# A change to a kernel

A Trainium2 kernel in Tile. Each change is traced through the code before it is run; then its result is given, and at the end why.

## The inputs

From the reference program:

~~~python
D_MODEL = 2048
BATCH = 1
SEQ = 256
DEPTH = 1
GDN_HEADS = 8
GDN_HEAD_DIM = 128
GDN_WIDTH = GDN_HEADS * GDN_HEAD_DIM
GDN_CONV = 4
GDN_CHUNK = 64
MOBA_HEADS = 8
MOBA_HEAD_DIM = 128
MOBA_WIDTH = MOBA_HEADS * MOBA_HEAD_DIM
MOBA_BLOCK = 256
MOBA_TOPK = 3
MOBA_QBLOCK = 64
ROPE_THETA = 500000.0
ROPE_DIM = MOBA_HEAD_DIM // 4
D_FF = 5632
FFN_CONV = 3
NORM_EPS = 1e-6
NEG_INF = -1e30
IN_SPLITS = (3 * GDN_WIDTH, GDN_HEADS, GDN_HEADS, GDN_WIDTH, 3 * MOBA_WIDTH, D_MODEL, D_MODEL)
IN_DIM = sum(IN_SPLITS)
MIX_WIDTH = D_MODEL
POOL_WIDTH = MIX_WIDTH // 2
RWKV_WIDTH = MIX_WIDTH - POOL_WIDTH
POOL_WINDOWS = (2, 4, 8, 16)
N_POOL_GROUPS = len(POOL_WINDOWS)
POOL_GROUP = POOL_WIDTH // N_POOL_GROUPS
HEAD_SIZE = 64
N_RWKV_HEADS = RWKV_WIDTH // HEAD_SIZE
D_DECAY_LORA = 64
D_AAA_LORA = 64
D_MV_LORA = 32
D_GATE_LORA = 160
D_FF_2 = 4 * D_MODEL
D_PLE = 256
GN_EPS = 64e-5
SHIFT_WIDTH = 3 * RWKV_WIDTH + D_DECAY_LORA + D_AAA_LORA + D_GATE_LORA
def setup_inputs(seed=0):
    out = dict(first_inputs(seed))
    for name, value in second_inputs(seed + 1).items():
        if name != "x":
            out[name + "_2"] = value
    return out
def setup_inputs(seed=0):
    import zlib
    import numpy as np
    out = dict(_drawn_inputs(seed))
    spreads = {}
    factors = {'ln1': 3.78,
     'gdn_norm': 6.972,
     'ln2': 3.351,
     'ffn_conv_bias': 6.657,
     'attn_norm_2': 3.914,
     'k_k_2': 59.2,
     'k_a_2': 3.153,
     'gn_g_2': 60.472,
     'gn_b_2': 63.992,
     'mlp_norm_2': 12.21,
     'ple_norm_2': 200.0,
     'final_norm_2': 21.348,
     'pool_scale_2': 3.318,
     'p_2': 8.0,
     'w_ple_gate_2': 8.0,
     'w_ple_proj_2': 8.0}
    for name, (base, spread) in spreads.items():
        noise = np.random.default_rng([zlib.crc32(name.encode()), seed]).standard_normal(out[name].shape)
        drawn = base * np.exp(spread * noise) if base else spread * noise
        out[name] = jnp.asarray(drawn.astype(out[name].dtype))
    for name, factor in factors.items():
        out[name] = (out[name] * factor).astype(out[name].dtype)
    return out
~~~

## The kernel

This version passes the check below. Parts that the changes do not touch are left out, as marked.

~~~python
import math
from contextlib import ExitStack
import numpy as np
import concourse.bass as bass
import concourse.tile as tile
from concourse import mybir
from concourse._compat import with_exitstack
F32 = mybir.dt.float32
F32R = mybir.dt.float32r
I32 = mybir.dt.int32
AF = mybir.ActivationFunctionType
ALU = mybir.AluOpType
AX = mybir.AxisListType
T = 256
D = 2048
KT = 16
KC = 2
NEG = -1e30
WINDOWS = (2, 4, 8, 16)
def _const_tables():
    p = np.arange(128)[:, None]
    f = np.arange(128)[None, :]
    t0, t1, t2 = [], [], []
    def add(tables, name, a):
        for t in tables:
            t.append((name, np.broadcast_to(a, (128, a.shape[1])).astype(np.float32)))
# ... lines 27 to 37 left out
    add([t1], "freq", np.tile(inv, 8)[:, None])
    add([t1], "sgn", np.tile(np.repeat([-1.0, 1.0], 16), 4)[:, None])
# ... lines 40 to 51 left out
        out.append((np.ascontiguousarray(np.concatenate([a for _, a in tab], axis=1)), cols))
    return out
CONSTS = _const_tables()
_t0 = float(np.float32(np.round(2 * math.pi * 2 ** 6) / 2 ** 6))
_t1 = float(np.round((2 * math.pi - _t0) * 2 ** 20) / 2 ** 20)
TWO_PI = (_t0, _t1, float(np.float32(2 * math.pi - _t0 - _t1)))
PI_LO = 3.1415925
PARAMS = [
# ... lines 60 to 64 left out
PROW, NROW = {}, []
for _i, _ps in enumerate(PARAMS):
    _o = 0
    for _n, _r in _ps:
        PROW[_n] = (_i, _o)
        _o += _r
    NROW.append(_o)
NPT = [-(-r // 128) for r in NROW]
def lockstep(gens):
    gens = list(gens)
    while gens:
        gens = [g for g in gens if next(g, gens) is not gens]
def flat(ap):
    names = " ".join(f"a{i}" for i in range(len(ap.shape)))
    return ap.rearrange(f"{names} -> ({names})")
@with_exitstack
def two_blocks_kernel(ctx: ExitStack, tc: tile.TileContext, I: dict, out: bass.AP, dbg=None):
    nc = tc.nc
    dbg = dbg or {}
    cpool = ctx.enter_context(tc.tile_pool(name="cpool", bufs=1))
    wraw = ctx.enter_context(tc.tile_pool(name="wraw", bufs=3))
    whi = ctx.enter_context(tc.tile_pool(name="whi", bufs=3))
    wlo = ctx.enter_context(tc.tile_pool(name="wlo", bufs=3))
    tmp = ctx.enter_context(tc.tile_pool(name="tmp", bufs=2))
    dram = ctx.enter_context(tc.tile_pool(name="dram", bufs=1, space=bass.MemoryType.DRAM))
    phase = ExitStack()
    quad = phase.enter_context(tc.tile_pool(name="quad", bufs=1))
    pp = ctx.enter_context(tc.tile_pool(name="pp", bufs=2, space=bass.MemoryType.PSUM))
    ps = ctx.enter_context(tc.tile_pool(name="ps", bufs=4, space=bass.MemoryType.PSUM))
    act, mm = nc.scalar.activation, nc.tensor.matmul
    tt, stt, ts = nc.vector.tensor_tensor, nc.vector.scalar_tensor_tensor, nc.vector.tensor_scalar
    tabs = {}
    def load_consts(i, pool, queue):
        a, cols = CONSTS[i]
        t = pool.tile([128, a.shape[1]], F32, tag=f"C{i}", name=f"C{i}", bufs=1)
        queue.dma_start(t, I[f"consts{i}"])
        for name, (o, w) in cols.items():
            tabs[name] = t[:, o:o + w]
    PT = [(quad, cpool)[i].tile([128, NPT[i] * 128], F32, tag=f"PT{i}", name=f"PT{i}") for i in range(2)]
    x = cpool.tile([128, KT, T], F32, tag="x", name="x")
    def c(name, lo=0, hi=128):
        return tabs[name][lo:hi]
    load_consts(0, cpool, nc.sync)
    ident, one = c("ident"), c("one")
    def prm(name, i, lo=0, hi=128, n=1):
        t, o = PROW[name]
        return PT[t][lo:hi, o + i:o + i + n]
    cnt = [0]
    def nm(s):
        cnt[0] += 1
        return f"{s}_{cnt[0]}"
    def Q(i, dt=F32, shape=(128, 4, T), name="q"):
        return quad.tile(list(shape), dt, tag=f"Q{i}", name=nm(name))
    def tm(tag, F, dt=F32, bufs=2, p=128, pool=None):
        shape = [p] + (list(F) if isinstance(F, (tuple, list)) else [F])
        return (pool or tmp).tile(shape, dt, tag=tag, name=nm(tag), bufs=bufs)
    def wk(tag, F, dt=F32, bufs=2, p=128):
        return tm(tag, F, dt, bufs, p, quad)
    def psum(F=512, p=128):
        shape = [p] + (list(F) if isinstance(F, (tuple, list)) else [F])
        return ps.tile(shape, F32, tag="ps", name=nm("ps"))
    def dump(name, ap):
        if name in dbg:
            nc.sync.dma_start(dbg[name], ap)
    xtok = [[Q(4 * i + q, shape=(128, 512), name="xtok") for q in range(4)] for i in range(2)]
    stq = [Q(8 + i, shape=(128, NPT[i], 128), name="stage") for i in range(2)]
    def load_param(name, rows, queue):
        t, o = PROW[name]
        src = flat(I[name])
        full = src.shape[0] // 128
        r = 0
        while r < full:
            g = o + r
            n = min(full - r, 128 - g % 128)
            queue.dma_start(stq[t][g % 128:g % 128 + n, g // 128],
                            src[r * 128:(r + n) * 128].rearrange("(a b) -> a b", b=128))
            r += n
        rem = src.shape[0] - full * 128
        if rem:
            g = o + full
            queue.dma_start(stq[t][g % 128:g % 128 + 1, g // 128, :rem], src[full * 128:].rearrange("(a b) -> a b", a=1))
    def place_params(t, i, n):
        pt = psum()
        nc.tensor.transpose(pt[:, :n], stq[t][:n, i], ident[:n, :n])
        act(PT[t][:, i * 128:i * 128 + n], pt[:, :n], AF.Copy)
    def other_params():
        t, o = PROW["mu_shift_2"]
        nc.gpsimd.memset(stq[1][:, (o + 26) // 128], 0.0)
        for ps_ in PARAMS:
            for name, rows in ps_:
                if name != "gdn_conv":
                    load_param(name, rows, nc.sync)
        for t in range(2):
            for i in range(NPT[t]):
                place_params(t, i, min(128, NROW[t] - 128 * i))
    ln_rows = tm("nacc", (2, T), bufs=1)[:16, 0, :128]
    nc.scalar.dma_start(ln_rows, I["ln1"].rearrange("o (a b) -> (o a) b", b=128))
    for q in range(4):
        for i in range(2):
            nc.sync.dma_start(xtok[i][q], I["x"][0, i * 128:(i + 1) * 128, q * 512:(q + 1) * 512])
    load_consts(1, quad, nc.scalar)
    load_param("gdn_conv", 96, nc.scalar)
    def rsqrt(dst, src, t):
        ts(out=t.bitcast(I32), in0=src.bitcast(I32), scalar1=1, scalar2=None, op0=ALU.logical_shift_right)
        ts(out=dst.bitcast(I32), in0=t.bitcast(I32), scalar1=-1, scalar2=0x5F3759DF, op0=ALU.mult, op1=ALU.add)
        for f in (3.0, 12.0, 768.0):
            tt(out=t, in0=dst, in1=dst, op=ALU.mult)
            tt(out=t, in0=t, in1=src, op=ALU.mult)
            stt(dst, t, -f, dst, ALU.add, ALU.mult)
        ts(out=dst, in0=dst, scalar1=-1.0 / 8192, scalar2=None, op0=ALU.mult)
    def tiny(shape):
        return tm("tiny", shape, bufs=8)
    def spread(col):
        p2 = psum()
        for i in range(2):
            mm(p2[:, i * 128:(i + 1) * 128], col[:, i:i + 1].to_broadcast([128, 128]), ident, start=(i == 0), stop=True,
               skip_group_check=True)
        rb = tm("rstd", T)
        act(rb, p2[:, :T], AF.Copy)
        return rb
    class Norm:
        def __init__(self, w, w2=None):
            self.w, self.w2 = w, w2
            self.h = cpool.tile([128, KT, T], F32R, tag="xh", name=nm("xh"))
            self.l = cpool.tile([128, KT, T], F32R, tag="xl", name=nm("xl"))
            self.acc = tm("nacc", (2, T), bufs=1)
        def square(self, j, k, add, **kw):
            if k == 0:
                act(self.acc[:, j], x[:, k], AF.Square, **kw)
            else:
                sq = tm("nsq", T, bufs=2)
                act(sq, x[:, k], AF.Square, **kw)
                add(out=self.acc[:, j], in0=self.acc[:, j], in1=sq, op=ALU.add)
        def split(self, k):
            s, w = x[:, k], self.w(k)
            act(self.h[:, k], s, AF.Identity, scale=w)
            stt(self.l[:, k], s, w, self.h[:, k].bitcast(F32), ALU.mult, ALU.subtract)
        def squares(self, k):
            self.square(0, k, nc.gpsimd.tensor_tensor)
            if self.w2 is not None:
                self.square(1, k, tt, scale=self.w2(k))
        def tile(self, k):
            self.split(k)
            self.squares(k)
        def mean(self, j):
            p = psum()
            for i in range(2):
                mm(p[:, i:i + 1], self.acc[:, j, i * 128:(i + 1) * 128], one, start=(i == 0), stop=True,
                   skip_group_check=True)
            m = tiny(2)
            ts(out=m, in0=p[:, :2], scalar1=1.0 / D, scalar2=None, op0=ALU.mult)
            return m
        def finish(self):
            m, r = self.mean(0), tiny(2)
            ts(out=m, in0=m, scalar1=1e-6, scalar2=None, op0=ALU.add)
            rsqrt(r, m, tiny(2))
            return r
        def ops(self):
            return [(self.h[:, k], self.l[:, k]) for k in range(KT)]
    def load_w(W, k0, nk, c0, ncol):
        r = wraw.tile([128, nk, ncol], F32, tag="raw", name=nm("raw"))
        nc.sync.dma_start(r, W[k0 * 128:(k0 + nk) * 128, c0:c0 + ncol].rearrange("(t p) c -> p t c", p=128))
        h = whi.tile([128, nk, ncol], F32R, tag="hi", name=nm("hi"))
        act(h, r, AF.Copy)
        l = wlo.tile([128, nk, ncol], F32R, tag="lo", name=nm("lo"))
        tt(out=l, in0=r, in1=h.bitcast(F32), op=ALU.subtract)
        return h, l
    def group(W, k0, ops, c0, widths, evac):
        nk = len(ops)
        P = pp.tile([128, 4, T], F32, tag="pp", name=nm("pp"))
        ncol = sum(widths)
        kn = max(KC, min(16, 1024 // ncol // 2 * 2))
        for kc in range(0, nk, kn):
            n = min(kn, nk - kc)
            h, l = load_w(W, k0 + kc, n, c0, ncol)
            for j in range(n):
                k = kc + j
                xh, xl = ops[k]
                o = 0
                for m, w in enumerate(widths):
                    first = k == 0 and (m % 2 == 0 or widths[m - 1] < w)
                    last = k == nk - 1
                    mm(P[:w, m], h[:, j, o:o + w], xh, start=first, stop=False, skip_group_check=True)
                    mm(P[:w, m], h[:, j, o:o + w], xl, start=False, stop=False, skip_group_check=True)
                    mm(P[:w, m], l[:, j, o:o + w], xh, start=False, stop=last, skip_group_check=True)
                    o += w
        for m, w in enumerate(widths):
            evac(m, P[:w, m])
    F4 = (128,) * 4
    def split(hi, lo, src):
        act(hi, src, AF.Copy)
        tt(out=lo, in0=src, in1=hi.bitcast(F32), op=ALU.subtract)
    pt = psum()
    nc.tensor.transpose(pt[:, :16], ln_rows, ident[:16, :16])
    ln1 = tm("fa", KT, bufs=1)
    nc.vector.tensor_copy(ln1, pt[:, :16])
    n1 = Norm(lambda k: ln1[:, k:k + 1])
    for k in range(KT):
        if k % 2 == 0:
            p = psum((2, T))
        for i in range(2):
            nc.tensor.transpose(p[:, k % 2, i * 128:(i + 1) * 128], xtok[i][k // 4][:, k % 4 * 128:k % 4 * 128 + 128], ident)
        if k % 2 == 1:
            nc.vector.tensor_copy(x[:, k - 1:k + 1], p)
            n1.split(k - 1)
            n1.split(k)
    for k in range(KT):
        n1.squares(k)
    r1 = spread(n1.finish())
    place_params(0, 0, 96)
    w_in = I["w_in"][0]
    xs = n1.ops()
    def conv_silu(dst, p, f):
        pad = tm("pad", T + 16)
        nc.gpsimd.memset(pad[:, :3], 0.0)
        tt(out=pad[:, 3:T + 3], in0=p, in1=r1, op=ALU.mult)
        a = tm("cva", T, bufs=3)
        act(a, pad[:, 3:T + 3], AF.Identity, scale=prm("gdn_conv", 72 + f))
        for j in range(3):
            stt(a, pad[:, j:j + T], prm("gdn_conv", 24 * j + f), a, ALU.mult, ALU.add)
        act(dst, a.rearrange("p (a b) -> p a b", a=2), AF.Silu)
    LO, HI = slice(0, 64), slice(64, 128)
    kq, vv = {}, {}
    def gdn_proj(half):
        kq[half] = [Q(3 * half + j, shape=(128, 2, 2, 2, 128), name="gdkq") for j in range(2)]
        vv[half] = Q(3 * half + 2, name="gdv")
        for j, part in enumerate("qkv"):
            f0 = 8 * j + 4 * half
            def ev(m, p):
                if part == "v":
                    dst = vv[half][:, m].rearrange("p (a b) -> p a b", a=2)
                else:
                    dst = kq[half][m // 2][:, m % 2, :, 1 - j]
                conv_silu(dst, p, f0 + m)
            group(w_in, 0, xs, f0 * 128, F4, ev)
    zs = {}
    def z_proj(half):
        dst = Q(6 + half, name="zs")
        zs[half] = dst
        def ev(m, p):
            t = tm("cva", T, bufs=3)
            tt(out=t, in0=p, in1=r1, op=ALU.mult)
            act(dst[:, m], t, AF.Silu)
        group(w_in, 0, xs, 3088 + half * 512, F4, ev)
    oah = [Q(8 + i, F32R, name="oah") for i in range(2)]
    oal = [Q(10 + i, F32R, name="oal") for i in range(2)]
    G = wk("G", (8, 2, 8), bufs=1)
    beta, gc, eg, kds, nbe, g, t0, t1 = (G[:, i] for i in range(8))
    def gdn_gates():
        ab = tm("cva", T, bufs=3)[:16]
        group(w_in, 0, xs, 3072, (16,), lambda m, p: tt(out=ab, in0=p, in1=r1[:16], op=ALU.mult))
        hp = tm("hp", (2, 8), bufs=1)
        nc.gpsimd.dma_start(hp[:, 0], I["gdn_a_log"][0:1, :].to_broadcast([128, 8]))
        nc.gpsimd.dma_start(hp[:, 1], I["gdn_dt_bias"][0:1, :].to_broadcast([128, 8]))
        abt = tm("abt", (2, 16), bufs=1)
        p = psum()
        for i in range(2):
            nc.tensor.transpose(p[:, i * 16:(i + 1) * 16], ab[:, i * 128:(i + 1) * 128], ident[:16, :16])
        nc.vector.tensor_copy(abt, p[:, :32].rearrange("p (a b) -> p a b", a=2))
        act(t0, abt[:, :, 0:8], AF.Exp, scale=-1.0)
        ts(out=t0, in0=t0, scalar1=1.0, scalar2=None, op0=ALU.add)
        nc.vector.reciprocal(beta, t0)
        y = tm("y8", (2, 8), bufs=1)
        tt(out=y, in0=abt[:, :, 8:16], in1=hp[:, 1:2].to_broadcast([128, 2, 8]), op=ALU.add)
        ts(out=t0, in0=y, scalar1=0.0, scalar2=None, op0=ALU.max)
        stt(t1, t0, -2.0, y, ALU.mult, ALU.add)
        act(t1, t1, AF.Exp)
        sa = tm("sa8", (2, 8), bufs=1)
        s2 = tm("s28", (2, 8), bufs=1)
        ts(out=s2, in0=t1, scalar1=2.0, scalar2=None, op0=ALU.add)
        nc.vector.reciprocal(s2, s2)
        tt(out=sa, in0=t1, in1=s2, op=ALU.mult)
        tt(out=s2, in0=sa, in1=sa, op=ALU.mult)
        ts(out=t1, in0=s2, scalar1=2.0 / 17, scalar2=2.0 / 15, op0=ALU.mult, op1=ALU.add)
        for d in (13, 11, 9, 7, 5, 3, 1):
            tt(out=t1, in0=t1, in1=s2, op=ALU.mult)
            ts(out=t1, in0=t1, scalar1=2.0 / d, scalar2=None, op0=ALU.add)
        tt(out=t1, in0=t1, in1=sa, op=ALU.mult)
        tt(out=t0, in0=t0, in1=t1, op=ALU.add)
        ea = tm("ea8", 8, bufs=1)
        act(ea, hp[:, 0], AF.Exp)
        for i in range(2):
            stt(g[:, i], t0[:, i], -1.0, ea, ALU.mult, ALU.mult)
        p = psum()
        mm(p[:, 0:16], c("upper"), g, start=True, stop=True)
        mm(p[:, 16:32], c("ones"), g, start=False, stop=True, skip_group_check=True)
        nc.vector.tensor_copy(gc, p[:, 0:16].rearrange("p (a b) -> p a b", a=2))
        act(eg, gc, AF.Exp)
        tt(out=kds, in0=p[:, 16:32].rearrange("p (a b) -> p a b", a=2), in1=gc, op=ALU.subtract)
        act(kds, kds, AF.Exp)
        stt(nbe, beta, -1.0, eg, ALU.mult, ALU.mult)
    def gdn_scales(half):
        p = psum()
        for m in range(4):
            sq = wk("E", (2, 2, 128), bufs=1)
            act(sq, kq[half][m // 2][:, m % 2], AF.Square)
            for i in range(2):
# ... lines 362 to 366 left out
        ts(out=n, in0=p[:, :16].rearrange("p (a b c) -> p a b c", a=2, b=2), scalar1=1e-6, scalar2=None, op0=ALU.add)
        F = tm("gsc", (6, 2, 4))
        rsqrt(F[:, 0:2], n, tiny((2, 2, 4)))
        rk, rq, bk, kdr, nber, egq = (F[:, i] for i in range(6))
        ts(out=rq, in0=rq, scalar1=128 ** -0.5, scalar2=None, op0=ALU.mult)
        tt(out=bk, in0=beta[:, :, hs], in1=rk, op=ALU.mult)
        tt(out=kdr, in0=kds[:, :, hs], in1=rk, op=ALU.mult)
        tt(out=nber, in0=nbe[:, :, hs], in1=rk, op=ALU.mult)
        tt(out=egq, in0=eg[:, :, hs], in1=rq, op=ALU.mult)
# ... lines 376 to 392 left out
        tt(out=mg, in0=ga.unsqueeze(2).to_broadcast([128, 2, 2, 128]), in1=pb, op=ALU.mult)
# ... lines 394 to 399 left out
        pt = psum((4, 128))
# ... lines 401 to 409 left out
    def gdn_post(h, scales, pre):
        half, m = divmod(h, 4)
        rk, rq, bk, kdr, nber, egq = scales
        KQ = kq[half][m // 2][:, m % 2]
# ... lines 414 to 424 left out
        ot = wk("e", (2, 128))
# ... lines 426 to 439 left out
        tt(out=ot[:, 1], in0=pv[:, 1], in1=qs, op=ALU.add)
# ... lines 441 to 445 left out
        ts(out=so, in0=so, scalar1=1.0 / 128, scalar2=1e-6, op0=ALU.mult, op1=ALU.add)
# ... lines 447 to 451 left out
        pt = psum()
# ... lines 453 to 459 left out
    def gdn_half(half):
        sc = gdn_scales(half)
        pre = [gdn_pre(4 * half + m, sc) for m in range(4)]
        Z = inverse16([p[0][:, 0] for p in pre], 2)
        lockstep(gdn_inverse(pre[m:m + 2], Z[:, m:m + 2]) for m in (0, 2))
        for m in (0, 2):
            lockstep(gdn_post(4 * half + m + i, sc, pre[m + i]) for i in range(2))
    def inverse16(At, n):
# ... lines 468 to 470 left out
        s1 = dram.tile([nh * n, 8 * step], F32, tag="s1", name=nm("s1"), bufs=2)
        s2 = dram.tile([2, npart, 256], F32, tag="s2", name=nm("s2"), bufs=2)
        U, Y = (wk(t, T)[:npart].rearrange("p (a b) -> p a b", a=16) for t in ("Ei", "Ei"))
# ... lines 474 to 478 left out
        for t in range(1, 16):
            w = wk("ivp", (16, 16))[:npart, :t, :t]
            tt(out=w, in0=Y[:, :t, :t], in1=U[:, :t, t:t + 1].rearrange("p a b -> p b a").to_broadcast([npart, t, t]),
               op=ALU.mult)
            nc.vector.tensor_reduce(Y[:, :t, t], w, axis=AX.X, op=ALU.add, negate=True)
        nc.sync.dma_start(s2[1], Y.rearrange("p a b -> p (a b)"))
        nc.gpsimd.tensor_copy(U, Y.rearrange("p a b -> p b a"))
        nc.sync.dma_start(s2[0], U.rearrange("p a b -> p (a b)"))
        Z = wk("Z", (nh, n, 2, 16), bufs=1)
        for j in range(2):
            s = s2[j]
            nc.sync.dma_start(Z[:, :, :, j].rearrange("p a b c -> p (a b) c"), bass.AP(tensor=s.tensor, offset=s.offset,
                                                     ap=[[16, 128], [2048, nh * n], [1, 16]]))
        return Z
    def inverse64(At, Z, tag, first=()):
        n = len(At)
        X = wk(tag, (n, 2, 64))
        nc.gpsimd.tensor_tensor(out=X.rearrange("p n j (b t) -> p (n j) b t", t=16),
                                in0=Z.rearrange("p n j t -> p (n j) t").unsqueeze(2).to_broadcast([128, 2 * n, 4, 16]),
                                in1=c("bm16").rearrange("p (b t) -> p b t", t=16).unsqueeze(1)
                                .to_broadcast([128, 2 * n, 4, 16]), op=ALU.mult)
        yield
        for w in (16, 32):
# ... lines 502 to 505 left out
            P = wk("ivp", (n, 64))
            tt(out=P, in0=pq, in1=c(f"lv{w}").unsqueeze(1).to_broadcast([128, n, 64]), op=ALU.mult)
            yield
            pd = psum((n, 2, 64))
            for i in range(n):
                for s in (LO, HI):
                    mm(pd[s, i, 1], P[s, i], X[s, i, 1], start=(i == 0), stop=True, skip_group_check=True)
                    if w == 16 or s in first:
                        mm(pd[s, i, 0], X[s, i, 1], P[s, i], start=False, stop=True, skip_group_check=True)
            if w == 32:
                return X, pd
            tt(out=X, in0=X, in1=pd, op=ALU.subtract)
            yield
    def gdn_inverse(pre, Z):
        At = [p[0][:, 0, i] for p in pre for i in range(2)]
        X, pd = yield from inverse64(At, Z.rearrange("p h n j t -> p (h n) j t"), "X", (LO,))
        tt(out=X[LO, :, 0], in0=X[LO, :, 0], in1=pd[LO, :, 0], op=ALU.subtract)
        for s in (LO, HI):
            for h in range(2):
                o = slice(2 * h, 2 * h + 2)
                tt(out=pre[h][0][s, 0, :, s], in0=X[s, o, 1], in1=pd[s, o, 1], op=ALU.subtract)
        yield
        pq = psum((4, 64))
        for i in range(4):
            mm(pq[HI, i], At[i][LO, HI], X[LO, i, 0], start=(i == 0), stop=True, skip_group_check=True)
        P = wk("ivp", (4, 64))
        act(P[HI], pq[HI], AF.Copy)
        yield
        pd = psum((4, 64))
        for i in range(4):
            mm(pd[LO, i], P[HI, i], At[i][HI, HI], start=(i == 0), stop=True, skip_group_check=True)
        for h in range(2):
            act(pre[h][0][LO, 0, :, HI], pd[LO, 2 * h:2 * h + 2], AF.Copy, scale=-1.0)
        yield
    rope = tm("nacc", (2, T), bufs=1)[:32]
    posi = tm("nsq", T, dt=I32, bufs=2)[:32]
    nc.gpsimd.dma_start(posi, I["positions"][0:1, :].to_broadcast([32, T]))
    ang = tm("cva", T, bufs=3)[:32]
    nc.vector.tensor_copy(ang, posi)
    ts(out=ang, in0=ang, scalar1=c("freq", 0, 32), scalar2=None, op0=ALU.mult)
    for j, shift in ((0, 0.25), (1, 0.0)):
        n = tm("cva", T, bufs=3)[:32]
        ts(out=n, in0=ang, scalar1=1.0 / (2 * math.pi), scalar2=shift, op0=ALU.mult, op1=ALU.add)
        ts(out=n, in0=n, scalar1=12582912.0, scalar2=None, op0=ALU.add)
        ts(out=n, in0=n, scalar1=12582912.0, scalar2=None, op0=ALU.subtract)
        r = rope[:, j]
        stt(r, n, -TWO_PI[0], ang, ALU.mult, ALU.add)
        for part in TWO_PI[1:]:
            stt(r, n, -part, r, ALU.mult, ALU.add)
        if j == 0:
            ts(out=r, in0=r, scalar1=math.pi / 2, scalar2=None, op0=ALU.add)
        ts(out=r, in0=r, scalar1=PI_LO, scalar2=-PI_LO, op0=ALU.min, op1=ALU.max)
        act(r, r, AF.Sin)
    ts(out=rope[:, 1], in0=rope[:, 1], scalar1=c("sgn", 0, 32), scalar2=None, op0=ALU.mult)
    def rotate(d):
        sh = tm("cva", T, bufs=3)[:32]
        nc.vector.stream_shuffle(sh, d, [(i + 16) % 32 for i in range(32)])
        nc.gpsimd.tensor_tensor(out=d, in0=d, in1=rope[:, 0], op=ALU.mult)
        nc.gpsimd.tensor_tensor(out=sh, in0=sh, in1=rope[:, 1], op=ALU.mult)
        nc.gpsimd.tensor_tensor(out=d, in0=d, in1=sh, op=ALU.add)
    qb = {}
    def attn_proj(half):
        qb[half] = [Q((12, 0)[half] + j, name="qb") for j in range(3)]
        for j in range(3):
            dst = qb[half][j]
            def ev(m, p):
                tt(out=dst[:, m], in0=p, in1=r1, op=ALU.mult)
                if j < 2:
                    rotate(dst[:32, m])
            group(w_in, 0, xs, 4112 + 1024 * j + 512 * half, F4, ev)
    obh, obl = {}, {}
    def attn_head(h):
# ... lines 578 to 585 left out
        s = wk("A", (4, 128))
        tt(out=s[:, 0:4:2], in0=p[:, 0:4:2], in1=c("amask").unsqueeze(1).to_broadcast([128, 2, 128]), op=ALU.add)
        act(s[:, 1], p[:, 1], AF.Copy)
        mx, sm = tiny(2), tiny(2)
        rng = ((0, 0, 1), (1, 1, 3))
        for i, a, b in rng:
            nc.vector.tensor_reduce(mx[:, i:i + 1], s[:, a:b], axis=AX.XY, op=ALU.max)
        ts(out=mx, in0=mx, scalar1=-(128 ** -0.5), scalar2=None, op0=ALU.mult)
        for i, a, b in rng:
            act(s[:, a:b], s[:, a:b], AF.Exp, scale=128 ** -0.5, bias=mx[:, i:i + 1], accum_out=sm[:, i:i + 1])
        nc.vector.reciprocal(sm, sm)
        for i, a, b in rng:
            ts(out=s[:, a:b], in0=s[:, a:b], scalar1=sm[:, i:i + 1], scalar2=None, op0=ALU.mult)
        pt, pv = psum((4, 128)), psum((4, 128))
        for j in range(3):
            nc.tensor.transpose(pt[:, j], s[:, j], ident)
        for i in range(2):
            nc.tensor.transpose(pv[:, i], v[:, i * 128:(i + 1) * 128], ident)
        pT, vT = wk("X", (3, 128)), wk("ivp", (2, 128))
        nc.vector.tensor_copy(pT, pt[:, :3])
        act(vT, pv[:, :2], AF.Copy)
        po = psum()
        mm(po[:, :128], vT[:, 0], pT[:, 0], start=True, stop=True)
        mm(po[:, 128:T], vT[:, 0], pT[:, 1], start=False, stop=False, skip_group_check=True)
        mm(po[:, 128:T], vT[:, 1], pT[:, 2], start=False, stop=True, skip_group_check=True)
        split(obh[half][:, m], obl[half][:, m], po[:, :T])
    gdn_proj(0)
    gdn_gates()
    other_params()
    z_proj(0)
    gdn_half(0)
    gdn_proj(1)
    z_proj(1)
    gdn_half(1)
    attn_proj(0)
    for h in range(4):
        attn_head(h)
    attn_proj(1)
    for h in range(4, 8):
        attn_head(h)
    sg = {}
    def gate(col, j):
        dst = sg[j] = Q(7, name="sg")
        def ev(m, p):
            t = tm("cva", T, bufs=3)
            tt(out=t, in0=p, in1=r1, op=ALU.mult)
            act(dst[:, m], t, AF.Sigmoid)
        group(w_in, 0, xs, col + 512 * j, F4, ev)
    def pairs(hs, ls):
        return [(h[:, m], l[:, m]) for h, l in zip(hs, ls) for m in range(4)]
    mg, mh, ml = {}, {}, {}
    oab = pairs(oah, oal)
    for j in range(4):
        gate(7184, j)
        mg[j] = Q((12, 13, 14, 15)[j], name="mg")
        group(I["w_branch_a"][0], 0, oab, 512 * j, F4,
              lambda m, p: tt(out=mg[j][:, m], in0=p, in1=sg[j][:, m], op=ALU.mult))
    obb = pairs([obh[i] for i in range(2)], [obl[i] for i in range(2)])
    for j in range(4):
        gate(9232, j)
        mh[j] = Q((8, 9, 10, 11)[j], F32R, name="mh")
        def ev(m, p):
            if m == 0:
                ml[j] = Q((0, 1, 2, 3)[j], F32R, name="ml")
            t = tm("cva", T, bufs=3)
            tt(out=t, in0=p, in1=sg[j][:, m], op=ALU.mult)
            tt(out=t, in0=t, in1=mg[j][:, m], op=ALU.add)
            split(mh[j][:, m], ml[j][:, m], t)
        group(I["w_branch_b"][0], 0, obb, 512 * j, F4, ev)
    def residual(W, k0, ops, norm=None, each=None):
        for j in range(4):
            def ev(m, p):
                k = 4 * j + m
                tt(out=x[:, k], in0=x[:, k], in1=p, op=ALU.add)
                if norm is not None:
                    norm.tile(k)
            group(W, k0, ops, 512 * j, F4, ev)
    n2 = Norm(lambda k: prm("ln2", k))
    residual(I["w_out"][0], 0, pairs([mh[j] for j in range(4)], [ml[j] for j in range(4)]), n2)
    r2 = spread(n2.finish())
    for k in range(KT):
        dump(f"x1_{k}", x[:, k])
    RING = ((4, 5), (6, 7), (12, 13), (14, 15), (8, 9), (10, 11), (0, 1))
    w_up, w_down = I["w_up"][0], I["w_down"][0]
    hid = {}
    xs = n2.ops()
    def conv3(p, f):
        pad = tm("pad", T + 16)
        nc.gpsimd.memset(pad[:, :2], 0.0)
        tt(out=pad[:, 2:T + 2], in0=p, in1=r2, op=ALU.mult)
        a = tm("cva", T, bufs=3)
        act(a, pad[:, 2:T + 2], AF.Identity, scale=prm("ffn_conv", 176 + f), bias=prm("ffn_conv_bias", f))
        for j in range(2):
            stt(a, pad[:, j:j + T], prm("ffn_conv", 88 * j + f), a, ALU.mult, ALU.add)
        return a
    def up1(i):
        sgq = Q(2 + i % 2, name="sgq")
        group(w_up, 0, xs, 512 * i, F4, lambda m, p: act(sgq[:, m], conv3(p, 4 * i + m), AF.Silu))
        hh, hl = (Q(s, F32R, name="hid") for s in RING[i % 7])
        hid[i] = (hh, hl)
        def ev(m, p):
            a = conv3(p, 44 + 4 * i + m)
            tt(out=a, in0=a, in1=sgq[:, m], op=ALU.mult)
            split(hh[:, m], hl[:, m], a)
        group(w_up, 0, xs, 5632 + 512 * i, F4, ev)
    def hidden(a, b):
        return pairs([hid[i][0] for i in range(a, b)], [hid[i][1] for i in range(a, b)])
    n3 = Norm(lambda k: fa[:, k:k + 1], lambda k: prm("final_norm", k))
    fa = tm("fa", KT, bufs=1)
    tt(out=fa, in0=prm("final_norm", 0, n=KT), in1=prm("attn_norm_2", 0, n=KT), op=ALU.mult)
# ... lines 696 to 706 left out
    quad = phase.enter_context(tc.tile_pool(name="mix", bufs=1))
    r3 = n3.finish()
    m4, r4 = n3.mean(1), tiny(2)
    tt(out=m4, in0=m4, in1=r3, op=ALU.mult)
    tt(out=m4, in0=m4, in1=r3, op=ALU.mult)
    ts(out=m4, in0=m4, scalar1=1e-6, scalar2=None, op0=ALU.add)
    rsqrt(r4, m4, tiny(2))
    tt(out=r4, in0=r4, in1=r3, op=ALU.mult)
    r4 = spread(r4)
    r3 = spread(r3)
    xs = n3.ops()
# ... lines 718 to 722 left out
    ts(out=omu, in0=prm("mu_shift_2", 0, n=27), scalar1=-1.0, scalar2=1.0, op0=ALU.mult, op1=ALU.add)
    oka = tm("oka", 8, bufs=1)
    ts(out=oka, in0=prm("k_a_2", 0, n=8), scalar1=-1.0, scalar2=1.0, op0=ALU.mult, op1=ALU.add)
    def shift(dst, p, f, n=128):
        pad = tm("pad", T + 16)[:n]
        nc.gpsimd.memset(pad[:, :1], 0.0)
        tt(out=pad[:, 1:T + 1], in0=p, in1=r4[:n], op=ALU.mult)
        t = tm("cva", T, bufs=3)[:n]
        act(t, pad[:, 1:T + 1], AF.Identity, scale=omu[:n, f:f + 1])
        stt(dst, pad[:, :T], prm("mu_shift_2", f, 0, n), t, ALU.mult, ALU.add)
    lt = [wk("Ei", T), wk("Ei", T), wk("dl0", (2, T), bufs=1)[:, 0]]
    def ev_lora(m, p):
        n = (128, 128, 32)[m]
        shift(lt[m][:n], p, 24 + m, n)
        if m == 0:
            act(lt[m][:64], lt[m][:64], AF.Tanh)
        else:
            act(lt[m][:n], lt[m][:n], AF.Sigmoid)
    group(w_in2, 0, xs, 4096, (128, 128, 32), ev_lora)
    load_consts(2, quad, nc.sync)
    LW, GW, GV = ([wk(t, (4, 128), bufs=4).rearrange("p a b -> p (a b)") for _ in range(2)] for t in ("L0", "L0", "L1"))
    for q in range(2):
        cols = slice(512 * q, 512 * q + 512)
        for t, lo, hi, src in ((LW, 0, 64, I["w_up_2"][0, :, cols]), (LW, 64, 128, I["a_up_2"][0, :, cols]),
                               (GW, 0, 128, I["g_up_2"][0, 0:128, cols]), (GV, 0, 32, I["g_up_2"][0, 128:160, cols])):
# ... lines 748 to 764 left out
    def rkv_proj(half):
        for j in range(3):
            f0 = 8 * j + 4 * half
            def ev(m, p):
                rkv[j, half, m] = wk(f"v{half}{m}" if j == 2 else f"rk{j}{m}", T, bufs=1)
                shift(rkv[j, half, m], p, f0 + m)
            group(w_in2, 0, xs, 1024 + 128 * f0, F4, ev)
    two = c("bones")[:, 0:128:64]
    def head_sums(p, m, src):
        for i in range(2):
            o = 4 * m + 2 * i
            mm(p[:, o:o + 2], src[:, i * 128:(i + 1) * 128], two, start=(m == i == 0), stop=True, skip_group_check=True)
    def head_spread(p, f, start=True):
        for i in range(2):
            for j, s in enumerate((LO, HI)):
                mm(p[s, i * 128:(i + 1) * 128], f[:, 2 * i + j:2 * i + j + 1].to_broadcast([128, 64]), ident,
                   start=(start and i == 0), stop=True, skip_group_check=True)
    rwh, rwl = [], []
    sides = ((LO, 0, LO, HI), (HI, 1, HI, LO))
    def c4(ap):
        return ap.rearrange("p (a b) -> p a b", a=4)
# ... lines 786 to 793 left out
        ts(out=n, in0=p[:, :16], scalar1=1e-24, scalar2=None, op0=ALU.max)
# ... lines 795 to 802 left out
    def rwkv_pre1(half, m, spread, pre):
# ... lines 804 to 807 left out
        E = wk("E", (4, 65))
# ... lines 809 to 813 left out
        PC = wk("PC", (4, 1), bufs=4)
# ... lines 815 to 817 left out
        L = [wk("L0", (4, 128), bufs=4), wk("L1", (4, 128), bufs=4)]
        BK = wk("BK", (4, 128))
# ... lines 820 to 830 left out
        GB = wk("GB", (4, 128), bufs=4)
# ... lines 832 to 850 left out
        SV = wk("SV", (4, 2, 64), bufs=4)
# ... lines 852 to 856 left out
        tt(out=v, in0=v, in1=pb[:, :T], op=ALU.mult)
# ... lines 858 to 860 left out
        pt = psum((4, 128))
        for i in range(4):
            nc.tensor.transpose(pt[:, i], bh[:, i], ident)
        BT = wk("BT", (4, 128), bufs=4)
# ... lines 865 to 867 left out
    def rwkv_inverse(m, pre, Z):
        GB = pre[2]
        X, pd = yield from inverse64([GB[:, i] for i in range(4)], Z[:, m], ("X", "BK")[m % 2])
        for s in (LO, HI):
            tt(out=GB[s, :, s], in0=X[s, :, 1], in1=pd[s, :, 1], op=ALU.subtract)
        yield
    def rwkv_chunk(j, pre, y):
        PC, L, GB, SV, BT = pre
# ... lines 876 to 878 left out
        R = wk("R", 64, bufs=4)
# ... lines 880 to 909 left out
        ts(out=n, in0=p[:, :16], scalar1=1.0 / 64, scalar2=64e-5, op0=ALU.mult, op1=ALU.add)
# ... lines 911 to 924 left out
    def rwkv_inverses(pre):
        Z = inverse16([p[2] for p in pre], 4)
        lockstep(rwkv_inverse(m, pre[m], Z) for m in range(4))
    def rwkv_chunks(half, pre):
        for j in range(4):
            for m in range(4):
                rwkv_chunk(j, pre[m], sw[4 * half + m])
    def pool_half(q):
        dh = [tm("nacc", (2, T), F32R, bufs=1), wk("dh", (2, T), F32R, bufs=1)]
        dl = [wk(f"dl{g}", (2, T), F32R, bufs=1) for g in range(2)]
        def ev(m, p):
            g, o = divmod(m, 2)
            win = WINDOWS[2 * q + g]
            u = tm("pad", T + 16)
            nc.gpsimd.memset(u[:, :16], 0.0)
            tt(out=u[:, 16:], in0=p, in1=r4, op=ALU.mult)
            s, w = u, 1
            while w < win:
                s2 = tm("pool", T + 16, bufs=2)
                nc.gpsimd.memset(s2[:, :16], 0.0)
                nc.gpsimd.tensor_tensor(out=s2[:, 16:], in0=s[:, 16:], in1=s[:, 16 - w:T + 16 - w], op=ALU.add)
                s, w = s2, 2 * w
            e = s[:, 16:32]
            tt(out=e, in0=e, in1=c(f"pc{win}"), op=ALU.mult)
            tt(out=e, in0=e, in1=u[:, 16:32], op=ALU.subtract)
            e = s[:, 32:]
            stt(e, e, 1.0 / win, u[:, 32:], ALU.mult, ALU.subtract)
            split(dh[g][:, o], dl[g][:, o], s[:, 16:])
        group(w_in2, 0, xs, 512 * q, F4, ev)
        for g in range(2):
            def ev2(m, p):
                f = 4 * q + 2 * g + m
                sc, hi = prm("pool_scale_2", f), dh[g][:, m]
                act(hi, p, AF.Copy, scale=sc)
                stt(dl[g][:, m], p, sc, hi.bitcast(F32), ALU.mult, ALU.subtract)
            ops = [(dh[g][:, i], dl[g][:, i]) for i in range(2)]
            group(I["pool_w_2"][0, 2 * q + g], 0, ops, 0, (128, 128), ev2)
        residual(I["w_out_2"][0], 4 * q, [(dh[g][:, i], dl[g][:, i]) for g in range(2) for i in range(2)])
    rkv_proj(0)
# ... lines 964 to 976 left out
    residual(I["w_out_2"][0], 12, list(zip(rwh[4:], rwl[4:])), n5)
    r5 = spread(n5.finish())
    for k in range(KT):
        dump(f"x4_{k}", x[:, k])
    phase.close()
    phase = ExitStack()
    quad = phase.enter_context(tc.tile_pool(name="ff2", bufs=1))
    xs = n5.ops()
    hid = {}
    w_up, w_down = I["w_ffn_up_2"][0], I["w_ffn_down_2"][0]
    ptok = Q(0, shape=(128, 2, T), name="ptok")
    nc.gpsimd.dma_start(ptok, I["p_2"][0, 0].rearrange("(a p) b -> p a b", p=128))
    peh, pel = wk("peh", (2, T), F32R, bufs=1), wk("pel", (2, T), F32R, bufs=1)
    pt = psum((2, T))
    for j in range(2):
        for i in range(2):
            nc.tensor.transpose(pt[:, j, i * 128:(i + 1) * 128], ptok[:, i, j * 128:(j + 1) * 128], ident)
    split(peh, pel, pt)
    pe = [(peh[:, j], pel[:, j]) for j in range(2)]
    def up2(i):
        hh, hl = (Q(s, F32R, name="hid") for s in (2 * (i % 7), 2 * (i % 7) + 1))
        hid[i] = (hh, hl)
        def ev(m, p):
            t = tm("cva", T, bufs=3)
            tt(out=t, in0=p, in1=r5, op=ALU.mult)
            stt(t, t, 0.0, t, ALU.max, ALU.mult)
            split(hh[:, m], hl[:, m], t)
        group(w_up, 0, xs, 512 * i, F4, ev)
    n6 = Norm(lambda k: prm("ple_norm_2", k))
    for i in range(16):
        up2(i)
        if i % 4 == 0 and i:
            residual(w_down, 4 * (i - 4), hidden(i - 4, i))
    residual(w_down, 48, hidden(12, 16), n6)
    for k in range(KT):
        dump(f"x5_{k}", x[:, k])
    r6 = spread(n6.finish())
    xs = n6.ops()
    pr = [Q(4 + j, name="pr") for j in range(4)]
    for j in range(4):
        group(I["w_ple_proj_2"][0], 0, pe, 512 * j, F4, lambda m, p: act(pr[j][:, m], p, AF.Copy))
    acc = tm("nacc", (2, T), bufs=1)
    ot = {}
    for j in range(4):
        xo = Q((8, 9)[j % 2], name="xo")
        def ev(m, p):
            k = 4 * j + m
            t = tm("cva", T, bufs=3)
            tt(out=t, in0=p, in1=r6, op=ALU.mult)
            act(t, t, AF.Sigmoid)
            tt(out=t, in0=t, in1=pr[j][:, m], op=ALU.mult)
            tt(out=x[:, k], in0=x[:, k], in1=t, op=ALU.add)
            act(xo[:, m], x[:, k], AF.Identity, scale=prm("final_norm_2", k))
            sq = acc[:, 0] if k == 0 else tm("nsq", T, bufs=2)
            act(sq, x[:, k], AF.Square)
            if k:
                nc.gpsimd.tensor_tensor(out=acc[:, 0], in0=acc[:, 0], in1=sq, op=ALU.add)
        group(I["w_ple_gate_2"][0], 0, xs, 512 * j, F4, ev)
        for i in range(2):
            pt = psum((4, 128))
            for m in range(4):
                nc.tensor.transpose(pt[:, m], xo[:, m, i * 128:(i + 1) * 128], ident)
            o = ot[i, j] = wk(f"ot{i}{j}", 512, bufs=1)
            nc.vector.tensor_copy(o, pt.rearrange("p a b -> p (a b)"))
    p = psum()
    for i in range(2):
        mm(p[:, i:i + 1], acc[:, 0, i * 128:(i + 1) * 128], one, start=(i == 0), stop=True, skip_group_check=True)
    n, rf = tiny(2), tiny(2)
    ts(out=n, in0=p[:, :2], scalar1=1.0 / D, scalar2=1e-6, op0=ALU.mult, op1=ALU.add)
    rsqrt(rf, n, tiny(2))
    for i in range(2):
        for j in range(4):
            o = ot[i, j]
            if j % 2:
                act(o, o, AF.Copy, scale=rf[:, i:i + 1])
            else:
                ts(out=o, in0=o, scalar1=rf[:, i:i + 1], scalar2=None, op0=ALU.mult)
            (nc.sync, nc.scalar)[i].dma_start(out[0, i * 128:(i + 1) * 128, 512 * j:512 * (j + 1)], o)
    phase.close()
_INS = ["x", "positions", "ln1", "w_in", "gdn_conv", "gdn_a_log", "gdn_dt_bias", "gdn_norm", "w_branch_a",
        "w_branch_b", "w_out", "ln2", "w_up", "ffn_conv", "ffn_conv_bias", "w_down", "final_norm", "p_2",
        "attn_norm_2", "w_in_2", "mu_shift_2", "pool_w_2", "pool_scale_2", "w0_2", "w_up_2", "a0_2", "a_up_2",
        "g_up_2", "k_k_2", "k_a_2", "r_k_2", "gn_g_2", "gn_b_2", "w_out_2", "mlp_norm_2", "w_ffn_up_2",
        "w_ffn_down_2", "ple_norm_2", "w_ple_gate_2", "w_ple_proj_2", "final_norm_2"]
_OUTS = [((1, 256, 2048), "float32")]
def kernel(**inputs):
    import concourse.bacc as _bacc
    from concourse.bass_utils import run_bass_kernel_spmd as _run
    nc = _bacc.Bacc("TRN2", target_bir_lowering=False, num_devices=1)
    arrays, I = {}, {}
    def give(name, a):
        arrays[f"in_{name}_dram"] = a
        I[name] = nc.dram_tensor(f"in_{name}_dram", a.shape, mybir.dt.from_np(a.dtype), kind="ExternalInput").ap()
    for name in _INS:
        give(name, np.ascontiguousarray(inputs[name]))
    for i, (a, _) in enumerate(CONSTS):
        give(f"consts{i}", a)
    out = nc.dram_tensor("out_0_dram", _OUTS[0][0], F32, kind="ExternalOutput").ap()
# ... lines 1075 to 1079 left out
~~~

## The check

Each version is built for the chip and then run in the instruction-level simulator with its race detector on. The run must end, and the outputs must be finite and agree with the reference within bounds. A version can fail by a data race, a semaphore race, a deadlock, NaN or inf, wrong values, a read of memory that it has not written, or a refusal by the build. The simulator fills memory that was never written with NaN and refuses most reads of bytes that still belong to an earlier tile. Tile gives a tile its slot at its first write; tiles of one tag take their slots in the order in which the code first writes them, while other ready work may be reordered; a deadlock over slots is found when the kernel is built.

## Change 1, to the kernel above

~~~diff
--- before.py
+++ after.py
@@ -126,7 +126,7 @@
     def dump(name, ap):
         if name in dbg:
             nc.sync.dma_start(dbg[name], ap)
-    xtok = [[Q(4 * i + q, shape=(128, 512), name="xtok") for q in range(4)] for i in range(2)]
+    xtok = [[Q((3, 4, 5, 6, 7, 12, 13, 14)[4 * i + q], shape=(128, 512), name="xtok") for q in range(4)] for i in range(2)]
     stq = [Q(8 + i, shape=(128, NPT[i], 128), name="stage") for i in range(2)]
     def load_param(name, rows, queue):
         t, o = PROW[name]
@@ -229,13 +229,15 @@
         l = wlo.tile([128, nk, ncol], F32R, tag="lo", name=nm("lo"))
         tt(out=l, in0=r, in1=h.bitcast(F32), op=ALU.subtract)
         return h, l
-    def group(W, k0, ops, c0, widths, evac):
+    def group(W, k0, ops, c0, widths, evac, before=None):
         nk = len(ops)
         P = pp.tile([128, 4, T], F32, tag="pp", name=nm("pp"))
         ncol = sum(widths)
         kn = max(KC, min(16, 1024 // ncol // 2 * 2))
         for kc in range(0, nk, kn):
             n = min(kn, nk - kc)
+            if before is not None:
+                before(kc)
             h, l = load_w(W, k0 + kc, n, c0, ncol)
             for j in range(n):
                 k = kc + j
@@ -259,19 +261,22 @@
     ln1 = tm("fa", KT, bufs=1)
     nc.vector.tensor_copy(ln1, pt[:, :16])
     n1 = Norm(lambda k: ln1[:, k:k + 1])
-    for k in range(KT):
-        if k % 2 == 0:
-            p = psum((2, T))
-        for i in range(2):
-            nc.tensor.transpose(p[:, k % 2, i * 128:(i + 1) * 128], xtok[i][k // 4][:, k % 4 * 128:k % 4 * 128 + 128], ident)
-        if k % 2 == 1:
-            nc.vector.tensor_copy(x[:, k - 1:k + 1], p)
-            n1.split(k - 1)
-            n1.split(k)
-    for k in range(KT):
-        n1.squares(k)
-    r1 = spread(n1.finish())
-    place_params(0, 0, 96)
+    r1 = None
+    def place_x(k):
+        p = psum((2, T))
+        for j in range(2):
+            o = (k + j) % 4 * 128
+            for i in range(2):
+                nc.tensor.transpose(p[:, j, i * 128:(i + 1) * 128], xtok[i][k // 4][:, o:o + 128], ident)
+        nc.vector.tensor_copy(x[:, k:k + 2], p)
+        for j in range(2):
+            n1.split(k + j)
+    def finish_n1():
+        nonlocal r1
+        for k in range(KT):
+            n1.squares(k)
+        r1 = spread(n1.finish())
+        place_params(0, 0, 96)
     w_in = I["w_in"][0]
     xs = n1.ops()
     def conv_silu(dst, p, f):
@@ -295,8 +300,10 @@
                     dst = vv[half][:, m].rearrange("p (a b) -> p a b", a=2)
                 else:
                     dst = kq[half][m // 2][:, m % 2, :, 1 - j]
+                if r1 is None:
+                    finish_n1()
                 conv_silu(dst, p, f0 + m)
-            group(w_in, 0, xs, f0 * 128, F4, ev)
+            group(w_in, 0, xs, f0 * 128, F4, ev, place_x if r1 is None else None)
     zs = {}
     def z_proj(half):
         dst = Q(6 + half, name="zs")
@@ -1015,43 +1022,53 @@
     pr = [Q(4 + j, name="pr") for j in range(4)]
     for j in range(4):
         group(I["w_ple_proj_2"][0], 0, pe, 512 * j, F4, lambda m, p: act(pr[j][:, m], p, AF.Copy))
-    acc = tm("nacc", (2, T), bufs=1)
-    ot = {}
-    for j in range(4):
-        xo = Q((8, 9)[j % 2], name="xo")
+    acc = tm("nacc", (2, T), bufs=1)[:, 0]
+    ot = [wk(f"ot{i}", D, bufs=1) for i in range(2)]
+    parts = ((0, 4), (4, 4), (8, 4), (12, 2), (14, 2))
+    sums = []
+    for g, (k0, nk) in enumerate(parts):
+        xo = Q((8, 9)[g % 2], name="xo")
         def ev(m, p):
-            k = 4 * j + m
+            k = k0 + m
             t = tm("cva", T, bufs=3)
             tt(out=t, in0=p, in1=r6, op=ALU.mult)
             act(t, t, AF.Sigmoid)
-            tt(out=t, in0=t, in1=pr[j][:, m], op=ALU.mult)
+            tt(out=t, in0=t, in1=pr[k // 4][:, k % 4], op=ALU.mult)
             tt(out=x[:, k], in0=x[:, k], in1=t, op=ALU.add)
             act(xo[:, m], x[:, k], AF.Identity, scale=prm("final_norm_2", k))
-            sq = acc[:, 0] if k == 0 else tm("nsq", T, bufs=2)
+            sq = acc if k == 0 else tm("nsq", T, bufs=2)
             act(sq, x[:, k], AF.Square)
-            if k:
-                nc.gpsimd.tensor_tensor(out=acc[:, 0], in0=acc[:, 0], in1=sq, op=ALU.add)
-        group(I["w_ple_gate_2"][0], 0, xs, 512 * j, F4, ev)
+            if k == 0 or k >= 14:
+                sums.append(sq)
+            else:
+                nc.gpsimd.tensor_tensor(out=acc, in0=acc, in1=sq, op=ALU.add)
+        group(I["w_ple_gate_2"][0], 0, xs, 128 * k0, (128,) * nk, ev)
+        if g == len(parts) - 1:
+            p = psum()
+            for i in range(2):
+                for n, sq in enumerate(sums):
+                    mm(p[:, i:i + 1], sq[:, i * 128:(i + 1) * 128], one, start=(i == n == 0), stop=(n == len(sums) - 1),
+                       skip_group_check=True)
+            n, rf = tiny(2), tiny(2)
+            ts(out=n, in0=p[:, :2], scalar1=1.0 / D, scalar2=1e-6, op0=ALU.mult, op1=ALU.add)
+            rsqrt(rf, n, tiny(2))
         for i in range(2):
             pt = psum((4, 128))
-            for m in range(4):
+            for m in range(nk):
                 nc.tensor.transpose(pt[:, m], xo[:, m, i * 128:(i + 1) * 128], ident)
-            o = ot[i, j] = wk(f"ot{i}{j}", 512, bufs=1)
-            nc.vector.tensor_copy(o, pt.rearrange("p a b -> p (a b)"))
-    p = psum()
-    for i in range(2):
-        mm(p[:, i:i + 1], acc[:, 0, i * 128:(i + 1) * 128], one, start=(i == 0), stop=True, skip_group_check=True)
-    n, rf = tiny(2), tiny(2)
-    ts(out=n, in0=p[:, :2], scalar1=1.0 / D, scalar2=1e-6, op0=ALU.mult, op1=ALU.add)
-    rsqrt(rf, n, tiny(2))
-    for i in range(2):
-        for j in range(4):
-            o = ot[i, j]
-            if j % 2:
+            o, src = ot[i][:, 128 * k0:128 * (k0 + nk)], pt[:, :nk].rearrange("p a b -> p (a b)")
+            if g < len(parts) - 1:
+                nc.vector.tensor_copy(o, src)
+            else:
+                ts(out=o, in0=src, scalar1=rf[:, i:i + 1], scalar2=None, op0=ALU.mult)
+    for j, (a, b) in enumerate(((0, 512), (512, 1024), (1024, 1536), (1536, D))):
+        for i in range(2):
+            o = ot[i][:, a:min(b, 128 * parts[-1][0])]
+            if i == 0:
                 act(o, o, AF.Copy, scale=rf[:, i:i + 1])
             else:
                 ts(out=o, in0=o, scalar1=rf[:, i:i + 1], scalar2=None, op0=ALU.mult)
-            (nc.sync, nc.scalar)[i].dma_start(out[0, i * 128:(i + 1) * 128, 512 * j:512 * (j + 1)], o)
+            nc.sync.dma_start(out[0, i * 128:(i + 1) * 128, a:b], ot[i][:, a:b])
     phase.close()
 _INS = ["x", "positions", "ln1", "w_in", "gdn_conv", "gdn_a_log", "gdn_dt_bias", "gdn_norm", "w_branch_a",
         "w_branch_b", "w_out", "ln2", "w_up", "ffn_conv", "ffn_conv_bias", "w_down", "final_norm", "p_2",
~~~

### Trace

1. The diff, hunk by hunk.
- `xtok` moves from tags Q0..Q7 to Q3..Q7 and Q12..Q14.
- `group` gains `before`, called with `kc` ahead of each `load_w`.
- The straight-line norm code becomes `place_x(k)` (transposes to a `ps` bank, copy into `x`, split into `xh`/`xl`) and `finish_n1()` (squares into the `nacc` and `nsq` tags, `rstd`, `place_params`). `r1` starts as None.
- `gdn_proj` calls `finish_n1` from the first evacuation and passes `place_x` to the first group.
- The tail has five column parts, `ot` as two tiles of 2048 columns, a list `sums` that keeps two `nsq` tiles, the last part scaled straight from PSUM, and all output DMAs on `nc.sync`.

2. The Q tags. Could a Q tag be needed by the first group while `xtok` holds it? `kq[0]` takes Q0 and Q1 and `vv[0]` takes Q2; `xtok` now takes 3, 4, 5, 6, 7, 12, 13, 14, and `stq` takes 8 and 9. The first evacuation writes Q0, which has no earlier holder. Later users of Q3..Q7 (`z_proj(0)` on Q6, `gdn_proj(1)` on Q3..Q5) are first written after every `place_x` in the code. The tags do not collide; this closes.

3. `place_x` trips. For `F4`, `ncol` is 512 and `kn = max(2, min(16, 1024 // 512 // 2 * 2))` is 2, so `kc` runs 0, 2, ..., 14.
- kc=0: `xtok[i][0]`, offsets 0 and 128, writing `x[:, 0:2]`.
- kc=6: `xtok[i][1]`, offsets 256 and 384, writing `x[:, 6:8]`.
- kc=14: `xtok[i][3]`, offsets 256 and 384, writing `x[:, 14:16]`.

Each call precedes the matmuls on `ops[kc]` and `ops[kc+1]`, so `xh` and `xl` are written before they are read. `xs = n1.ops()` is now built earlier, but it only makes views. The transposes go to a `ps` bank, not to the two banks of `P`, so the open accumulation groups keep their written bits. This closes.

4. The name `r1`. `r1 = None` sits in the enclosing function, `nonlocal r1` binds there, and `conv_silu` reads it at call time. On the first group it is None, so `before` is `place_x`; evacuation m=0 runs `finish_n1()` before `conv_silu`. For "k" and "v" it is set. `gdn_gates` and `z_proj` come later. The name closes.

5. Slots taken in `finish_n1`. Did the move change the order of first writes in a tag with one slot? `self.acc = tm("nacc", (2, T), bufs=1)` is made in `Norm.__init__`, but its first write is `act(self.acc[:, j], x[:, k], AF.Square, **kw)` at k == 0, inside `squares`. This ran at the top before; now it runs when `gdn_proj(0)` is called.
Who else uses `nacc`? `ln_rows = tm("nacc", (2, T), bufs=1)[:16, 0, :128]` is first, written by a DMA and read by the ln1 transpose; it is released early. Then there is `rope = tm("nacc", (2, T), bufs=1)[:32]`. That block is straight-line code between `gdn_inverse` and `rotate`, and its first write is `stt(r, n, -TWO_PI[0], ang, ALU.mult, ALU.add)` at j=0. The call `gdn_proj(0)` stands after the definition of `attn_head`, further down.

6. The order of first writes on the single `nacc` slot, then:
- before the change: `ln_rows`, `n1.acc`, `rope`;
- after the change: `ln_rows`, `rope`, `n1.acc`.

When does `rope` leave the slot? Its readers are the two lines in `rotate` with `in1=rope[:, 0]` and `in1=rope[:, 1]`, called from `attn_proj(0)` and `attn_proj(1)` for j < 2. The last is in `attn_proj(1)`. There `d` is `dst[:32, m]`, written by `tt(out=dst[:, m], in0=p, in1=r1, op=ALU.mult)`. That needs `r1`.
`r1 = spread(n1.finish())` needs `mean(0)`, whose matmuls read `self.acc[:, j, ...]`. So `n1.acc` waits for the slot of `rope`, `rope` waits for its readers, and those wait for `r1`, which waits for `n1.acc`. The cycle is closed.

7. Could reordering break the cycle? First writes within one tag follow code order, so `n1.acc` cannot go ahead of `rope`. `rope` itself depends only on positions, constants and `cva`/`nsq` tiles, so nothing stops it from taking the slot once `ln_rows` is released. Is there a second slot? Every printed `nacc` call says `bufs=1`. The left-out lines cannot move the printed `gdn_proj(0)` call ahead of the rope block. The wait is permanent, on every schedule.

8. The tail's sums. parts end with (12, 2) and (14, 2). k=0 writes `acc`; k=1..13 add into it; k=14 and 15 keep two `nsq` tiles, which are exactly its two buffers, and no later `nsq` write waits for them. `sums` is [acc, sq14, sq15]. Only the first matmul has `start=True`; column 1 then meets clear bits and overwrites at n=0, then adds. The Trainium skill's PSUM page gives this rule: a first matmul clears the bits over the whole bank on the quadrants it writes, and a later one without `start` overwrites where the bit is clear. This closes.

9. The tail's columns and widths. For nk=2, `widths` is (128, 128), `ncol` is 256 and `kn` is 4, so a weight tile is 4 × 256 × 4 = 4096 bytes, as with 2 × 512. Parts 0..3 copy columns 0..1791 unscaled, and part 4 writes 1792..2047 scaled. The final loop scales [0,512), [512,1024), [1024,1536) and [1536,1792), so each column is scaled once, and the DMAs cover 0..2047. `ot` takes 2 × 8192 bytes against 8 × 2048 before: equal. `ts` with one PSUM input and an SBUF [128,1] scalar is legal for VectorE. The tail closes.

10. Weighing. The only fault found is the inverted order on `nacc`: `rope` holds the single slot until `attn_proj(1)`, while the accumulator on which `r1` rests needs it. It arises on every schedule and is met when slots are assigned at build, before any value is computed. The forecast is a deadlock.

Verdict before the run: it deadlocks (chance of passing: 4 in 100).

### Result

The version deadlocked.

~~~text
DeadlockException: Deadlock detected!
Tile pad_89_563 (needed by I-564, InstMemset from kernel.py::284) is waiting for a slot of tag 'pad' of pool 'tmp' (bufs=2); all of that tag's slots are held by pad_85_545, pad_87_554.
Tile pool_3143_22979 (needed by I-22980, InstMemset from kernel.py::951) is waiting for a slot of tag 'pool' of pool 'tmp' (bufs=2); all of that tag's slots are held by pool_3139_22957, pool_3141_22968.
Tile nacc_16_115 (needed by I-471, InstActivation from kernel.py::193) is waiting for a slot of tag 'nacc' of pool 'tmp' (bufs=1); all of that tag's slots are held by nacc_22_121.
Tile nsq_65_478 (needed by I-479, InstActivation from kernel.py::196) is waiting for a slot of tag 'nsq' of pool 'tmp' (bufs=2); all of that tag's slots are held by nsq_63_472, nsq_64_475.
Tile pp_126_858 (needed by I-865, InstMatmult from kernel.py::249) is waiting for a slot of tag 'pp' of pool 'pp' (bufs=2); all of that tag's slots are held by pp_30_150, pp_93_581.
Tile hi_137_951 (needed by I-952, InstActivation from kernel.py::228) is waiting for a slot of tag 'hi' of pool 'whi' (bufs=3); all of that tag's slots are held by hi_128_861, hi_131_891, hi_134_921.
Tile raw_145_1039 (needed by I-1040, InstDMACopy from kernel.py::226) is waiting for a slot of tag 'raw' of pool 'wraw' (bufs=3); all of that tag's slots are held by raw_136_949, raw_139_979, raw_142_1009.
If the tiles on a line above must be live at the same time, raise bufs= for their tag or give some of them another tag.
  line 1092, in kernel: with tile.TileContext(nc) as tc:
~~~

## Trying a fix

Step 6 found it. In the `nacc` line, `nacc_16_115` is `n1.acc`, waiting at I-471 (line 193); the holder `nacc_22_121` is `rope`; the other lines are queues. The repair must write `n1.acc` before `rope`; tracing `gdn_proj(0)` earlier does so without another buffer.

~~~diff
--- before.py
+++ after.py
@@ -545,4 +545,5 @@
             act(pre[h][0][LO, 0, :, HI], pd[LO, 2 * h:2 * h + 2], AF.Copy, scale=-1.0)
         yield
+    gdn_proj(0)
     rope = tm("nacc", (2, T), bufs=1)[:32]
     posi = tm("nsq", T, dt=I32, bufs=2)[:32]
@@ -617,5 +618,4 @@
         mm(po[:, 128:T], vT[:, 1], pT[:, 2], start=False, stop=True, skip_group_check=True)
         split(obh[half][:, m], obl[half][:, m], po[:, :T])
-    gdn_proj(0)
     gdn_gates()
     other_params()
~~~

The order on `nacc` becomes `ln_rows`, `n1.acc`, `rope` again, and `n1.acc` is released after `mean(0)`. `gdn_proj(0)` needs only names defined above its new place. Its `cva` tiles now precede the three of `rope`, but each is released by its own `Silu`; no space is added. The remaining risk is a fault in the rewritten tail, whose columns, `nsq` count and accumulation flags hold on a recount. Chance of passing: 90 in 100.

The patched version passed the check.

The run confirms that `n1.acc` before `rope` on `nacc` ends the deadlock, and that the tail passes with it; the patched version was not run on a chip. The patch cures the fault for the check and keeps every part of the change; only the trace of `gdn_proj(0)` moves. "The repair must write `n1.acc` before `rope`" is too strong: a separate tag for `rope` would also break the cycle.

## Why change 1 failed

The rule that decides the case stands under "The check": a tile gets its slot at its first write, and tiles of one tag are first written in the order of the code. With `bufs=1`, a tile written earlier must therefore be releasable without any result of a tile written later. In the kernel that passed before, the squares and `finish` stood as straight-line code ahead of the rope block, and that place alone protected the order.

On a chip. The build stops while the instructions are being ordered, so no program exists and nothing reaches a chip.

The trace in hindsight. Steps 5 and 6 decided it, and both hold: the inverted order on the single `nacc` slot and the loop through `r1`. Step 7 is right that the printed order fixes this on every schedule. The patched version leaves the tail alone, so its pass also bears out steps 8 and 9 in the simulator.

To carry over. When a change defers a tile's first write into a later call, list every other tile of that tag by first write in the code's new order, and check that those written earlier leave it a slot: they must not hold all of the tag's slots while each needs the deferred tile's result, directly or through other tiles, before it can be released. With `bufs=1`, one such tile is enough to deadlock.
